# A change to a kernel

A Trainium2 kernel in raw Bass. Each change is traced through the code before it is run; then its result is given, and at the end why.

## The inputs

From the reference program:

~~~python
D_MODEL = 1024
BATCH = 1
SEQ = 256
DEPTH = 2
DEC_BATCH = 8
DEC_SEQ = 1
PAST_LEN = 2048
PAGE_SIZE = 128
N_MIXERS = 2
N_RET_LAYERS = (DEPTH + 1) // 2
N_GLA_LAYERS = DEPTH // 2
RET_HEADS = 4
RET_DK = D_MODEL // RET_HEADS
RET_DV = 2 * RET_DK
RET_CHUNK = 64
ROPE_BASE = 10000.0
GLA_HEADS = 4
GLA_DK = D_MODEL // (2 * GLA_HEADS)
GLA_DV = D_MODEL // GLA_HEADS
GLA_RANK = 16
GLA_TAU = 16.0
GLA_CHUNK = 16
N_EXPERTS = 64
TOP_K = 8
N_GROUPS = 8
TOPK_GROUPS = 4
D_EXPERT = D_MODEL // 4
D_SHARED = D_EXPERT
ROUTED_SCALE = 2.5
MOE_BLOCK = 128
EPS = 1e-6
kernel_name = "hybrid_retnet_gla_moe_adaln_step"
_drawn_inputs = setup_inputs
def setup_inputs(seed: int = 0) -> dict:
    key = jax.random.key(seed)
    ks = iter(jax.random.split(key, 40))
    def nrm(shape, scale):
        return jax.random.normal(next(ks), shape, jnp.float32) * scale
    def gain(shape):
        return 1.0 + nrm(shape, 0.02)
    D = D_MODEL
    ret_w = 2 * RET_HEADS * RET_DK + 2 * RET_HEADS * RET_DV
    gla_w = 2 * GLA_HEADS * GLA_DK + 2 * GLA_HEADS * GLA_DV
    return {
        "x_prompt": nrm((BATCH, SEQ, D), 1.0),
        "x_sample": nrm((DEC_BATCH, DEC_SEQ, D), 1.0),
        "state_ret": nrm((N_RET_LAYERS, DEC_BATCH, RET_HEADS, RET_DK, RET_DV), 0.1),
        "state_gla": nrm((N_GLA_LAYERS, DEC_BATCH, GLA_HEADS, GLA_DK, GLA_DV), 0.1),
        "c_prompt": nrm((BATCH, D), 1.0),
        "c_sample": nrm((DEC_BATCH, D), 1.0),
        "ret_w_in": nrm((N_RET_LAYERS, D, ret_w), D ** -0.5),
        "ret_norm_g": gain((N_RET_LAYERS, RET_HEADS * RET_DV)),
        "ret_w_out": nrm((N_RET_LAYERS, RET_HEADS * RET_DV, D), (RET_HEADS * RET_DV) ** -0.5),
        "gla_w_in": nrm((N_GLA_LAYERS, D, gla_w), D ** -0.5),
        "gla_w_a1": nrm((N_GLA_LAYERS, D, GLA_RANK), D ** -0.5),
        "gla_w_a2": nrm((N_GLA_LAYERS, GLA_RANK, GLA_HEADS * GLA_DK), GLA_RANK ** -0.5),
        "gla_b_a": nrm((N_GLA_LAYERS, GLA_HEADS * GLA_DK), 0.1),
        "gla_norm_g": gain((N_GLA_LAYERS, GLA_HEADS * GLA_DV)),
        "gla_w_out": nrm((N_GLA_LAYERS, GLA_HEADS * GLA_DV, D), (GLA_HEADS * GLA_DV) ** -0.5),
        "ada_w": nrm((DEPTH, D, 6 * D), 0.5 * D ** -0.5),
        "ada_b": nrm((DEPTH, 6 * D), 0.02),
        "norm_mix_g": gain((DEPTH, D)),
        "norm_ffn_g": gain((DEPTH, D)),
        "moe_w_router": nrm((DEPTH, D, N_EXPERTS), D ** -0.5),
        "moe_router_bias": nrm((DEPTH, N_EXPERTS), 0.01),
        "moe_w_gate": nrm((DEPTH, N_EXPERTS, D, D_EXPERT), D ** -0.5),
        "moe_w_up": nrm((DEPTH, N_EXPERTS, D, D_EXPERT), D ** -0.5),
        "moe_w_down": nrm((DEPTH, N_EXPERTS, D_EXPERT, D), D_EXPERT ** -0.5),
        "sh_w_gate": nrm((DEPTH, D, D_SHARED), D ** -0.5),
        "sh_w_up": nrm((DEPTH, D, D_SHARED), D ** -0.5),
        "sh_w_down": nrm((DEPTH, D_SHARED, D), D_SHARED ** -0.5),
        "final_norm_g": gain((D,)),
    }
def setup_inputs(seed=0):
    import zlib
    import numpy as np
    out = dict(_drawn_inputs(seed))
    spreads = {}
    factors = {'ret_norm_g': 2.702, 'gla_norm_g': 5.946, 'final_norm_g': 3.088}
    for name, (base, spread) in spreads.items():
        noise = np.random.default_rng([zlib.crc32(name.encode()), seed]).standard_normal(out[name].shape)
        drawn = base * np.exp(spread * noise) if base else spread * noise
        out[name] = __import__('jax').numpy.asarray(drawn.astype(out[name].dtype))
    for name, factor in factors.items():
        out[name] = (out[name] * factor).astype(out[name].dtype)
    return out
~~~

## The kernel

This version passes the check below. Parts that the changes do not touch are left out, as marked.

~~~python
import concourse.bass as bass
import numpy as np
from concourse import mybir
from contextlib import ExitStack
F32 = mybir.dt.float32
BF16 = mybir.dt.bfloat16
I32 = mybir.dt.int32
ALU = mybir.AluOpType
ACT = mybir.ActivationFunctionType
AX = mybir.AxisListType
P = 128
D = 1024
DC = D // P
TP = 256
NS = 8
T = TP + NS
# ... lines 17 to 20 left out
RH, RDK, RDV = 4, 256, 512
GH, GDK, GDV = 4, 128, 256
# ... lines 23 to 33 left out
RING = 12
# ... lines 35 to 72 left out
GAMMA = [float(1.0 - 2.0 ** (-5.0 - h)) for h in range(RH)]
class Chain:
    def __init__(self, sem):
        self.sem, self.n = sem, 0
    def link(self, eng, ins):
        self.n += 1
        ins.then_inc(self.sem, 1)
        eng.wait_ge(self.sem, self.n)
class Core:
    pass
def build(nc, inp, out, dbg=None):
    ctx = ExitStack()
    with ctx:
        k = Core()
        k.nc, k.inp, k.out = nc, inp, out
        def sb(name, cols, dt=F32, parts=P):
            return ctx.enter_context(nc.sbuf_tensor(name, [parts, cols], dt))
        k.persistent = [nc.alloc_semaphore(name=n) for n in
# ... lines 91 to 97 stand in the diff
        k.sem = lambda name: k.mine.append(nc.alloc_semaphore(name=name)) or k.mine[-1]
        k.ring = sb("ring", RING * SLOT)
        k.tab = sb("tab", TABW)
        k.x = sb("xT", DC * T)[:, :].rearrange("p (c t) -> p c t", c=DC)
        k.h = sb("hT", DC * T)[:, :].rearrange("p (c t) -> p c t", c=DC)
        k.mod = sb("mod", DEPTH * 48 * NCOND)[:, :].rearrange("p (l g c s) -> p l g c s", l=DEPTH, g=6, c=DC)
        k.gain = sb("gain", DEPTH * 2 * DC * NCOND)[:, :].rearrange("p (l n c s) -> p l n c s", l=DEPTH, n=2, c=DC)
        k.vec = sb("vec", 164)
        k.rstd = sb("rstd", RH * T)
        k.size = 19800
        k.scratch = sb("scratch", k.size)
        k.ps = ctx.enter_context(nc.psum_tensor("ps", [P, 8, 512], F32))
        k.y = nc.dram_tensor("expert_rows", (NE * CAP + XBP * CAP, D), F32, kind="Internal").ap()
        k.const = lambda name: k.tab[:, TAB[name][0]:TAB[name][1]]
        k.ident = k.const("ident")
# ... lines 113 to 115 left out
        k.ret_g = k.vec[:, 128:144]
        k.gla_g = k.vec[:, 144:152]
        k.fin_g = k.vec[:, 152:160]
        k.b_a = k.vec[:, 160:164]
        k.ring_full, k.ring_free = k.persistent[0:RING], k.persistent[RING:2 * RING]
        k.plan, k.issued = plan_loads(inp), 0
        k.stage = {}
        for n, (what, _) in enumerate(k.plan):
# ... lines 124 to 148 left out
        def _(pool):
            for s in k.mine:
                pool.sem_clear(s)
# ... lines 152 to 154 left out
def dump(k):
    nc, s = k.nc, k.sem("dumped")
    with nc.Block() as block:
        @block.sync
        def _(sp):
            sp.dma_start(k.out["dbg_x"], k.x.rearrange("p c t -> p (c t)")).then_inc(s, 16)
            sp.dma_start(k.out["dbg_h"], k.h.rearrange("p c t -> p (c t)")).then_inc(s, 16)
            sp.dma_start(k.out["dbg_mod"], k.mod.rearrange("p l g c s -> p (l g c s)")).then_inc(s, 16)
            sp.wait_ge(s, 48)
def plan_loads(inp):
    plan = []
    def columns(what, w, width):
        kc, n = w.shape[0] // P, w.shape[1] // width
# ... lines 168 to 177 left out
    for layer in range(DEPTH):
# ... lines 179 to 188 left out
def slot(k, n, inner):
    s = n % RING
    return k.ring[:, s * SLOT:(s + 1) * SLOT].rearrange("p (k n) -> p k n", n=inner)
def load_until(k, sp, last):
    while k.issued < min(last, len(k.plan)):
        n = k.issued
        src = k.plan[n][1]
        if n >= RING:
            sp.wait_ge(k.ring_free[n % RING], n // RING)
        sp.dma_start(slot(k, n, src.shape[2]), src).then_inc(k.ring_full[n % RING], 16)
        k.issued += 1
def wait_slot(k, pe, n):
    pe.wait_ge(k.ring_full[n % RING], 16 * (n // RING + 1))
def wait_used(k, eng, n):
    eng.wait_ge(k.ring_free[n % RING], n // RING + 1)
def setup(k):
    nc, inp = k.nc, k.inp
    s_tab, s_in, s_cond = k.sem("tables_loaded"), k.sem("inputs_loaded"), k.sem("cond_loaded")
    s_silu, s_tr, s_cp = k.sem("cond_silu"), k.sem("inputs_transposed"), k.sem("transposed_copied")
    sc = k.scratch
    xn = sc[:, 0:TT * D].rearrange("p (t d) -> p t d", t=TT)
    vn = sc[:, 3072:3072 + 2 * P].rearrange("p (t d) -> p t d", t=2)
    cn = sc[0:NCOND, 3400:3400 + D]
    k.condT = sc[:, 5000:5000 + DC * 32].rearrange("p (c s) -> p c s", c=DC)
    with nc.Block() as block:
        @block.sync
        def _(sp):
# ... lines 216 to 221 left out
            at = 0
# ... lines 223 to 231 left out
        def _(act):
            act.wait_ge(s_cond, 32)
            nc.scalar.activation(cn, cn, ACT.Silu).then_inc(s_silu, 1)
# ... lines 235 to 254 left out
        def _(v):
            k.dve.link(v, nc.vector.memset(k.condT, 0.0))
            v.wait_ge(s_tr, 1)
            nc.vector.tensor_copy(k.condT[:, :, 0:NCOND], k.ps[:, 0, 0:DC * NCOND].rearrange("p (c s) -> p c s", c=DC))\
                .then_inc(s_cp, 1)
            v.wait_ge(s_tr, 2)
            nc.vector.tensor_copy(k.vec[:, :], k.ps[:, 1, 0:164]).then_inc(s_cp, 1)
            for c in range(DC):
                v.wait_ge(s_tr, 3 + c)
                nc.vector.tensor_copy(k.x[:, c, :], k.ps[:, 2 + c % 2, 0:T]).then_inc(s_cp, 1)
def conditioning(k):
    nc = k.nc
    n0, rounds, groups = k.stage["ada"], 4, RING // 4
    s_mod, s_row, s_tr, s_out = (k.sem(f"mod_{n}") for n in ("products", "rows_out", "transposed", "out"))
    rows = k.scratch[:, 6000:6000 + groups * 256].rearrange("p (g n) -> p g n", g=groups)
    mod = k.mod.rearrange("p l g c s -> p (l g c) s")
    with nc.Block() as block:
        @block.sync
        def _(sp):
            load_until(k, sp, n0 + RING * rounds + RING)
        @block.tensor
        def _(pe):
            with pe.Fori(0, rounds) as r:
                for g in range(groups):
# ... lines 279 to 281 left out
                    for c in range(DC):
                        for j in range(4):
# ... lines 284 to 286 left out
                            if c == DC - 1:
                                mm.then_inc(k.ring_free[4 * g + j], 1)
                    pe.wait_ge(s_row, r * groups + g + 1 + groups)
                    pe.wait_ge(s_out, r * groups + g + 1)
# ... lines 291 to 295 left out
        def _(act):
            act.sem_inc(s_row, groups)
            with act.Fori(0, rounds) as r:
                for g in range(groups):
                    for j in range(4):
                        act.wait_ge(k.ring_free[4 * g + j], r + 1)
                    nc.scalar.copy(rows[:, g], k.ps[:, g, 0:256]).then_inc(s_row, 1)
        @block.vector
        def _(v):
            v.sem_inc(s_out, groups)
            with v.Fori(0, rounds) as r:
                for g in range(groups):
# ... lines 308 to 310 left out
                    nc.vector.tensor_tensor(mod[:, to, :].rearrange("p (j m) s -> p j m s", m=2), src,
                                            k.vec[:, to].rearrange("p (j m) -> p j m", m=2).unsqueeze(3)
                                            .to_broadcast([P, 4, 2, NCOND]), ALU.add).then_inc(s_out, 1)
            v.wait_ge(s_out, groups * rounds + groups)
# ... lines 315 to 320 left out
def norm(k, layer, which, then):
    nc = k.nc
    tag = f"{layer}{which}"
    s_sq, s_sum, s_ms, s_rt = (k.sem(f"norm{tag}_{n}") for n in ("squared", "summed", "meansq", "root"))
    s_prod = k.sem(f"norm{tag}_scaled")
    sq = k.scratch[:, 0:DC * T].rearrange("p (c t) -> p c t", c=DC)
    tmp = k.scratch[:, DC * T:DC * T + T]
    root = k.scratch[:, DC * T + T:DC * T + 2 * T]
    rstd = k.rstd[:, 0:T]
    final_norm = layer == DEPTH
    with nc.Block() as block:
        @block.scalar
        def _(act):
            for c in range(DC):
                nc.scalar.activation(sq[:, c, :], k.x[:, c, :], ACT.Square).then_inc(s_sq, 1)
            act.wait_ge(s_ms, 1)
            nc.scalar.activation(root, tmp, ACT.Sqrt).then_inc(s_rt, 1)
            if not final_norm:
                for c in range(DC):
                    act.wait_ge(s_prod, c + 1)
                    nc.scalar.activation(k.h[:, c, 0:TP], k.h[:, c, 0:TP], ACT.Identity,
                                         bias=k.mod[:, layer, 3 * which, c, 0:1])
        @block.tensor
        def _(pe):
            for c in range(DC):
                pe.wait_ge(s_sq, c + 1)
                mm = nc.tensor.matmul(k.ps[:, 0, 0:T], k.ones, sq[:, c, :], start=(c == 0), stop=(c == DC - 1))
            mm.then_inc(s_sum, 1)
        @block.vector
        def _(v):
            v.wait_ge(s_sum, 1)
            nc.vector.tensor_scalar(tmp, k.ps[:, 0, 0:T], 1.0 / D, EPS, ALU.mult, ALU.add).then_inc(s_ms, 1)
            v.wait_ge(s_rt, 1)
# ... lines 354 to 359 left out
            for c in range(DC):
                nc.vector.scalar_tensor_tensor(k.h[:, c, 0:TP], k.x[:, c, 0:TP], k.gain[:, layer, which, c, 0:1],
                                               rstd[:, 0:TP], ALU.mult, ALU.mult).then_inc(s_prod, 1)
# ... lines 363 to 365 left out
            k.dve.link(v, nc.vector.tensor_tensor(hs, hs, k.gain[:, layer, which, :, 1:NCOND], ALU.mult))
            nc.vector.tensor_tensor(hs, hs, k.mod[:, layer, 3 * which, :, 1:NCOND], ALU.add)
def add_gated(k, v, chunk, psum, gate, tmp):
    nc = k.nc
    nc.vector.scalar_tensor_tensor(k.x[:, chunk, 0:TP], psum[:, 0:TP], gate[:, chunk, 0:1], k.x[:, chunk, 0:TP],
                                   ALU.mult, ALU.add)
    k.dve.link(v, nc.vector.tensor_tensor(tmp, psum[:, TP:T], gate[:, chunk, 1:NCOND], ALU.mult))
    return nc.vector.tensor_tensor(k.x[:, chunk, TP:T], tmp, k.x[:, chunk, TP:T], ALU.add)
def retention(k):
    nc, inp, out = k.nc, k.inp, k.out
    sc = k.scratch
    at = [0]
    def area(cols):
# ... lines 379 to 394 stand in the diff
    with nc.Block() as block:
        @block.sync
        def _(sp):
            load_until(k, sp, n_in + 16 + RING)
        @block.tensor
        def _(pe):
            for t in range(16):
                wait_slot(k, pe, n_in + t)
# ... lines 403 to 406 left out
                w = slot(k, n_in + t, 256)
# ... lines 408 to 411 left out
                mm.then_inc(k.ring_free[(n_in + t) % RING], 1)
        @block.vector
        def _(v):
            for t in range(8):
                wait_used(k, v, n_in + t)
                dst, scale = (q, 1.0) if t < 4 else (kk, RDK ** -0.5)
# ... lines 418 to 426 left out
        def _(act):
            for t in range(8, 16):
                wait_used(k, act, n_in + t)
                for m in range(2):
                    ins = nc.scalar.copy(vo[:, 2 * (t - 8) + m], k.ps[:, 2 * (t % 2) + m, 0:T])
                ins.then_inc(s_vc, 1)
    tr, trs, s_at, s_o, s_st = (k.sem(f"ret_{n}") for n in ("tokens_first", "keys_first", "scores", "heads", "state"))
    c_v, c_k, c_at, c_o, c_st = (k.sem(f"ret_{n}") for n in (
        "values_out", "keys_out", "scores_out", "heads_out", "state_out"))
    c_out = k.stored["ret_state_stored"]
    with nc.Block() as block:
        @block.tensor
        def _(pe):
            for h in range(RH):
# ... lines 441 to 467 left out
                if h:
                    pe.wait_ge(c_st, 2 * h - 1)
                for c in range(2):
                    if c:
                        pe.wait_ge(c_st, 2 * h + 1)
# ... lines 473 to 487 left out
        def _(act):
            for h in range(RH):
# ... lines 490 to 492 left out
                for j in range(2):
                    nc.scalar.copy(vn[:, h % 2, j, :], k.ps[:, j, :])
                nc.scalar.copy(vs[:, h * RDV:(h + 1) * RDV], k.ps[0:NS, 3, :]).then_inc(c_v, 1)
                act.wait_ge(s_o, h + 1)
                for c in range(2):
                    ins = nc.scalar.copy(vo[:, 4 * h + 2 * c:4 * h + 2 * c + 2, 0:TP],
                                         k.ps[:, 5 + c, :].rearrange("p (c t) -> p c t", c=2))
# ... lines 500 to 505 stand in the diff
                    v.wait_ge(s_st, 2 * h - 2)
                for j in range(2):
                    ins = nc.vector.tensor_scalar(kn[:, h % 2, j, :], k.ps[:, 2, j * TP:(j + 1) * TP],
                                                  k.const("kdec")[:, j * RH + h:j * RH + h + 1], None, ALU.mult)
                ins.then_inc(c_k, 1)
                v.wait_ge(s_at, h + 1)
                if h:
                    v.wait_ge(s_o, h)
                dec = k.const("decay")[:, h * TP:(h + 1) * TP]
                nc.vector.tensor_tensor(att[:, 0:TP], k.ps[:, 4, 0:TP], dec, ALU.mult)
                nc.vector.tensor_tensor(att[:, TP:TP + P], k.ps[:, 4, TP:TP + P], dec[:, 0:P],
                                        ALU.mult).then_inc(c_at, 1)
                for c in range(2):
# ... lines 519 to 571 stand in the diff
                act.wait_ge(s_bc, u + 1)
                for c in range(2):
# ... lines 574 to 597 stand in the diff
    with nc.Block() as block:
        @block.tensor
        def _(pe):
            if center:
                for h in range(heads):
                    for c in range(per):
                        mm = nc.tensor.matmul(k.ps[:, h, 0:T], k.ones, o[:, per * h + c, :], start=(c == 0),
                                              stop=(c == per - 1))
                    mm.then_inc(s_mu, 1)
            for n in range(heads * per):
                h, c = divmod(n, per)
                pe.wait_ge(s_sq, n + 1)
                mm = nc.tensor.matmul(k.ps[:, 4 + h, 0:T], k.ones, squares[:, n % 2], start=(c == 0),
                                      stop=(c == per - 1))
                mm.then_inc(s_ss, 1)
        @block.scalar
        def _(act):
            for n in range(heads * per):
                if center:
                    act.wait_ge(s_cen, n + 1)
                if n >= 2:
                    act.wait_ge(s_ss, n - 1)
                nc.scalar.activation(squares[:, n % 2], o[:, n, :], ACT.Square).then_inc(s_sq, 1)
            act.wait_ge(s_ms, heads)
            nc.scalar.activation(root[:, 1].rearrange("p h t -> p (h t)"), root[:, 0].rearrange("p h t -> p (h t)"),
                                 ACT.Sqrt).then_inc(s_rt, 1)
        @block.vector
        def _(v):
            if center:
                for n in range(heads * per):
                    v.wait_ge(s_mu, n // per + 1)
                    nc.vector.scalar_tensor_tensor(o[:, n, :], k.ps[:, n // per, 0:T], -1.0 / width, o[:, n, :],
                                                   ALU.mult, ALU.add).then_inc(s_cen, 1)
                v.wait_ge(s_cen, heads * per)
            for h in range(heads):
                v.wait_ge(s_ss, per * (h + 1))
                nc.vector.tensor_scalar(root[:, 0, h, :], k.ps[:, 4 + h, 0:T], 1.0 / width, EPS, ALU.mult,
                                        ALU.add).then_inc(s_ms, 1)
            v.wait_ge(s_rt, 1)
            k.dve.link(v, nc.vector.reciprocal(rstd.rearrange("p h t -> p (h t)"),
# ... lines 638 to 647 stand in the diff
    with nc.Block() as block:
        @block.sync
        def _(sp):
# ... lines 651 to 667 stand in the diff
                for m in range(per):
                    n = per * t + m
# ... lines 670 to 692 stand in the diff
                if n < DC - 1:
                    v.wait_ge(s_add, n + 1)
def gla(k):
    nc, inp, out = k.nc, k.inp, k.out
    sc = k.scratch
    at = [0]
    def area(cols):
        at[0] += cols
        assert at[0] <= k.size
        return sc[:, at[0] - cols:at[0]]
    q = area(GH * T).rearrange("p (c t) -> p c t", c=GH)
    kk = area(GH * T).rearrange("p (c t) -> p c t", c=GH)
    vo = area(8 * T).rearrange("p (c t) -> p c t", c=8)
    z = area(GH * T).rearrange("p (c t) -> p c t", c=GH)
    ez = area(GH * T).rearrange("p (c t) -> p c t", c=GH)
    az = area(GH * T).rearrange("p (c t) -> p c t", c=GH)
    alpha = area(GH * NS).rearrange("p (c t) -> p c t", c=GH)
    edge = area(GH * 2 * 3).rearrange("p (h j n) -> p h j n", h=GH, j=2)
    last_ = area(GH)
    qe = area(TP)
    ke = area(TP)
    q0 = area(P)
    kd = area(TP)
    fac = area(4 * TP).rearrange("p (b t) -> p b t", b=4)
    knat = area(TP).rearrange("p (j n) -> p j n", j=2)
    vn = area(2 * GDV).rearrange("p (j n) -> p j n", j=2)
    att = area(TP).rearrange("p (j n) -> p j n", j=2)
    s1 = area(GDV)
    s2 = area(2 * GDV).rearrange("p (b n) -> p b n", b=2)
# ... lines 722 to 728 stand in the diff
    n_in, n_out = k.stage["gla_in"], k.stage["gla_out"]
    s_w, s_low, s_lowc, s_z, s_zc, s_qk, s_abs, s_exp, s_ln, s_cum, s_edge, s_al = (k.sem(f"gla_{n}") for n in (
        "gate_weights", "low_rank", "low_rank_out", "logits", "logits_out", "copied", "absolute", "exp", "log",
        "cumulated", "edges", "alphas"))
    with nc.Block() as block:
        @block.sync
        def _(sp):
            sp.dma_start(a1, inp["gla_w_a1"][0].rearrange("(c p) r -> p c r", p=P)).then_inc(s_w, 16)
            sp.dma_start(a2, inp["gla_w_a2"][0]).then_inc(s_w, 16)
            load_until(k, sp, n_in + 8 + RING)
        @block.tensor
        def _(pe):
# ... lines 741 to 745 left out
            for t in range(8):
                wait_slot(k, pe, n_in + t)
# ... lines 748 to 754 left out
                mm.then_inc(k.ring_free[(n_in + t) % RING], 1)
# ... lines 756 to 763 left out
        def _(act):
# ... lines 765 to 770 left out
            for t in range(8):
                wait_used(k, act, n_in + t)
# ... lines 773 to 782 left out
                if t == 1:
                    act.wait_ge(s_abs, 1)
                    flat = lambda a: a.rearrange("p c t -> p (c t)")
                    nc.scalar.activation(flat(ez), flat(az), ACT.Exp, scale=-1.0).then_inc(s_exp, 1)
# ... lines 787 to 793 left out
        def _(v):
            link = lambda ins: k.dve.link(v, ins)
            v.wait_ge(s_zc, GH)
# ... lines 797 to 810 left out
    tv, s_f, s_e, s_kt, s_a, s_s1, s_o, s_s2 = (k.sem(f"gla_{n}") for n in (
        "tokens_first", "factors", "decayed", "keys_first", "scores", "state_mid", "heads", "state_last"))
    c_v, c_k, c_a, c_s1, c_o, c_s2 = (k.sem(f"gla_{n}") for n in (
        "values_out", "keys_out", "scores_out", "state_mid_out", "heads_out", "state_out"))
    c_out = k.stored["gla_state_stored"]
    with nc.Block() as block:
        @block.tensor
        def _(pe):
            for h in range(GH):
# ... lines 820 to 844 left out
                nc.tensor.matmul(k.ps[:, 4, 0:GDV], knat[:, 0, :], vn[:, 0, :], start=True, stop=True).then_inc(s_s1, 1)
                nc.tensor.matmul(k.ps[:, 5, 0:GDV], knat[:, 1, :], vn[:, 1, :], start=True, stop=True).then_inc(s_s2, 1)
# ... lines 847 to 857 left out
        def _(act):
            for h in range(GH):
# ... lines 860 to 869 left out
                nc.scalar.activation(fac[:, 3, 0:P], z[:, h, P:TP], ACT.Exp, scale=1.0 / TAU).then_inc(s_f, 1)
# ... lines 871 to 874 left out
                nc.scalar.copy(vs[:, h * GDV:(h + 1) * GDV], k.ps[0:NS, 1, 0:GDV]).then_inc(c_v, 1)
# ... lines 876 to 879 left out
        def _(v):
            for h in range(GH):
# ... lines 882 to 895 left out
                nc.vector.tensor_copy(s1, k.ps[:, 4, 0:GDV]).then_inc(c_s1, 1)
                v.wait_ge(c_s1, h + 1)
                v.wait_ge(s_s2, h + 1)
                if h >= 2:
                    v.wait_ge(c_out, 16 * (h - 1))
                nc.vector.scalar_tensor_tensor(s2[:, h % 2], s1, last_[:, h:h + 1], k.ps[:, 5, 0:GDV], ALU.mult,
                                               ALU.add).then_inc(c_s2, 1)
        @block.gpsimd
        def _(pool):
            for h in range(GH):
# ... lines 906 to 914 stand in the diff
            for b in range(NS):
# ... lines 916 to 926 stand in the diff
                pool.wait_ge(s_stb[b], 16 * NS // 2)
        @block.tensor
        def _(pe):
            for b in range(NS + 1):
                if b < NS:
                    for i in range(2):
                        if b >= 1:
# ... lines 934 to 947 stand in the diff
                for h in range(GH):
                    act.wait_ge(s_bc, 2 * b + h // 2 + 1)
                    if b:
# ... lines 951 to 968 stand in the diff
    s_tr, s_cp, s_st = k.sem("y_token_major"), k.sem("y_copied"), k.sem("y_stored")
    y = k.scratch[:, 0:TT * D].rearrange("p (t d) -> p t d", t=TT)
    with nc.Block() as block:
        @block.tensor
        def _(pe):
            for t, (t0, n) in enumerate(TOKENS):
                for c in range(DC):
                    mm = nc.tensor.transpose(k.ps[0:n, 2 * t + c // 4, (c % 4) * P:(c % 4 + 1) * P],
                                             k.h[:, c, t0:t0 + n], k.ident)
                mm.then_inc(s_tr, 1)
        @block.vector
        def _(v):
            for t, (_, n) in enumerate(TOKENS):
                v.wait_ge(s_tr, t + 1)
                nc.vector.tensor_copy(y[0:n, t, :], k.ps[0:n, 2 * t:2 * t + 2, :].rearrange("p b d -> p (b d)"))\
                    .then_inc(s_cp, 1)
        @block.sync
        def _(sp):
            for t, (t0, n) in enumerate(TOKENS):
                sp.wait_ge(s_cp, t + 1)
                dst = out["y_prompt"][0, t0:t0 + n] if t < 2 else out["y_sample"].rearrange("b o d -> (b o) d")
                sp.dma_start(dst, y[0:n, t, :]).then_inc(s_st, 16)
            sp.wait_ge(s_st, 16 * TT)
def experts(k, layer):
    nc, inp = k.nc, k.inp
    sc = k.scratch
    at = [0]
    def area(cols):
        at[0] += cols
        assert at[0] <= k.size, at[0]
        return sc[:, at[0] - cols:at[0]]
# ... lines 1000 to 1038 left out
    ident, ones, before, iota = k.ident, k.ones, k.const("before"), k.const("iota")
    s_w, s_log, s_sc, s_rk, s_ch, s_nat, s_natc, s_hi = (k.sem(f"{tag}_{n}") for n in (
        "router_loaded", "logits", "scores", "ranks", "chosen", "token_major", "parts", "high_part"))
    s_zero, s_clear = k.sem(f"{tag}_zeros"), k.sem(f"{tag}_rows_cleared")
    s_shs, s_shh, s_shd, s_shx, s_fill = (k.sem(f"{tag}_{n}") for n in (
        "shared_silu", "shared_hidden", "shared_down", "shared_added", "scores_filled"))
    with nc.Block() as block:
        @block.sync
        def _(sp):
            sp.dma_start(wr, inp["moe_w_router"][layer].rearrange("(c p) e -> p c e", p=P)).then_inc(s_w, 16)
            sp.dma_start(bias, inp["moe_router_bias"][layer:layer + 1, :].to_broadcast([P, NE])).then_inc(s_w, 16)
            load_until(k, sp, n_sh + 3 + RING)
            if layer == 0:
                sp.wait_ge(s_zero, 1)
                sp.dma_start(k.y[NE * CAP:, :].rearrange("(b p) d -> p b d", p=P),
                             rows.unsqueeze(1).to_broadcast([P, XBP * CAP // P, D])).then_inc(s_clear, 16)
                sp.wait_ge(s_clear, 16)
# ... lines 1056 to 1203 left out
    s_hot, s_gat, g_even, g_odd, s_gu, s_sil, s_hid, s_dn, r_even, r_odd, s_store = (k.sem(f"{tag}_{n}") for n in (
# ... lines 1205 to 1273 left out
        def _(pe):
            gather(pe, 0)
            with pe.Fori(0, ROUNDS - 1) as r:
                pe_round(pe, r, False)
            pe_round(pe, ROUNDS - 1, True)
# ... lines 1279 to 1396 left out
                    def link(ins):
                        steps[0] += 1
                        ins.then_inc(x_step, 1)
                        v.wait_ge(x_step, STEPS * b + steps[0])
# ... lines 1401 to 1440 left out
        def _(sp):
            load_until(k, sp, n_moe + ROUNDS * RING + RING)
# ... lines 1443 to 1471 left out
        def _(pool):
            pool.wait_ge(s_idx, 1)
            for i, (t, j) in enumerate(items):
                n = TOKENS[t][1]
                if i >= 3:
                    pool.wait_ge(s_use, i - 2)
                pool.indirect_dma_start(out=gath[0:n, i % 3, :], out_offset=None, in_=k.y,
                                        in_offset=bass.IndirectOffsetOnAxis(ap=row_index[0:n, t, j:j + 1], axis=0))\
                    .then_inc(k.row_fetched[i % 3], 16)
        @block.tensor
        def _(pe):
            pe.wait_ge(s_use, len(items))
            for c in range(DC):
                for t, (t0, n) in enumerate(TOKENS):
                    mm = nc.tensor.matmul(k.ps[:, c, t0:t0 + n], acc[0:n, t, c * P:(c + 1) * P], ident[0:n, 0:n],
                                          start=True, stop=True)
                mm.then_inc(s_acc, 1)
# ... lines 1489 to 1495 left out
def kernel(**inputs):
# ... lines 1497 to 1499 left out
    arrays, inp, out = {}, {}, {}
    for name in _INS + ["tables"]:
        a = np.ascontiguousarray(tables() if name == "tables" else inputs[name])
        arrays[f"in_{name}"] = a
        inp[name] = nc.dram_tensor(f"in_{name}", a.shape, mybir.dt.from_np(a.dtype), kind="ExternalInput").ap()
# ... lines 1505 to 1509 left out
~~~

## The check

Each version is built for the chip and then run in the instruction-level simulator with its race detector on. The run must end, and the outputs must be finite and agree with the reference within bounds. A version can fail by a data race, a semaphore race, a deadlock, NaN or inf, wrong values, a read of memory that it has not written, or a refusal by the build. The simulator fills memory that was never written with NaN and refuses most reads of bytes that still belong to an earlier tile. The race detector takes semaphore waits and drains, with what follows from them, as order. Queue order serves between TensorE's matmuls and transposes, except in the row-tile case below; on another engine it does not order a compute instruction's write after an earlier compute instruction's read, whatever the distance. It also counts as data races, when nothing orders them, two engines on one PSUM bank and 32-partition quadrant, reads included; two matmuls from different row tiles of one tiling mode into one bank and quadrant; and two Pool instructions in which different Q7 cores both read or both write the same 16 partitions, the cores being counted from each operand's start partition. A wait on an engine's compute instruction covers its earlier compute instructions. Most reads of SBUF or PSUM bytes last written under another tensor's name are refused, padding included.

## Change 1, to the kernel above

~~~diff
--- before.py
+++ after.py
@@ -91,7 +91,7 @@
                         [f"ring_full{s}" for s in range(RING)] + [f"ring_free{s}" for s in range(RING)]
                         + ["vector_step"]]
         k.stored = {n: nc.alloc_semaphore(name=n) for n in
-                    ["ret_state_stored"] + [f"ret_sample_state_stored{b}" for b in range(4)]
+                    ["ret_state_stored"] + [f"ret_sample_state_stored{b}" for b in range(8)]
                     + ["gla_state_stored"] + [f"gla_sample_state_stored{b}" for b in range(2)]}
         k.row_fetched = [nc.alloc_semaphore(name=f"row_fetched{b}") for b in range(3)]
         k.mine = []
@@ -379,16 +379,22 @@
         at[0] += cols
         assert at[0] <= k.size
         return sc[:, at[0] - cols:at[0]]
+    vo = area(16 * T).rearrange("p (c t) -> p c t", c=16)
+    vs = area(2048)[0:NS, :]
+    qs = area(DC * NS).rearrange("p (c s) -> p c s", c=DC)
+    ks = area(DC * NS).rearrange("p (c s) -> p c s", c=DC)
+    here = at[0]
     q = area(DC * T).rearrange("p (c t) -> p c t", c=DC)
     kk = area(DC * T).rearrange("p (c t) -> p c t", c=DC)
-    vo = area(16 * T).rearrange("p (c t) -> p c t", c=16)
-    vs = area(2048)[0:NS, :]
     vn = area(2 * 1024).rearrange("p (b j n) -> p b j n", b=2, j=2)
     kn = area(2 * 512).rearrange("p (b j n) -> p b j n", b=2, j=2)
     att = area(384)
-    st = area(4 * 1024).rearrange("p (b c n) -> p b c n", b=4, c=2)
+    sp_ = area(2 * 1024).rearrange("p (b c n) -> p b c n", b=2, c=2)
     tmp = area(4 * T).rearrange("p (b t) -> p b t", b=4)
-    outer = vn[:, 0]
+    at[0] = here
+    gate = area(16 * T).rearrange("p (c t) -> p c t", c=16)
+    st = area(8 * 1024).rearrange("p (b c n) -> p b c n", b=8, c=2)
+    qz = area(DC * NS * NS)
     n_in, n_out = k.stage["ret_in"], k.stage["ret_out"]
     cos, sin = k.const("cos"), k.const("sin")
     s_rot, s_vc = k.sem("ret_rotated"), k.sem("ret_values_copied")
@@ -500,6 +506,8 @@
                 ins.then_inc(c_o, 1)
         @block.vector
         def _(v):
+            nc.vector.tensor_copy(qs, q[:, :, TP:T])
+            nc.vector.tensor_copy(ks, kk[:, :, TP:T])
             for h in range(RH):
                 v.wait_ge(trs, h + 1)
                 if h >= 2:
@@ -519,53 +527,78 @@
                     v.wait_ge(s_st, 2 * h + c + 1)
                     if h >= 2 and c == 0:
                         v.wait_ge(c_out, 16 * (h - 1))
-                    nc.vector.tensor_copy(st[:, h % 2, c, :], k.ps[:, 7, :]).then_inc(c_st, 1)
+                    nc.vector.tensor_copy(sp_[:, h % 2, c, :], k.ps[:, 7, :]).then_inc(c_st, 1)
         @block.gpsimd
         def _(pool):
             for h in range(RH):
                 pool.wait_ge(c_st, 2 * h + 2)
                 pool.dma_start(out["ret_prompt"][0, 0, h].rearrange("(c p) n -> p c n", p=P),
-                               st[:, h % 2]).then_inc(c_out, 16)
+                               sp_[:, h % 2]).then_inc(c_out, 16)
                 pool.wait_ge(c_out, 16 * (h + 1))
-    s_bc, s_out, s_new, s_q = (k.sem(f"ret_sample_{n}") for n in ("values_spread", "outer", "state_new", "read"))
-    s_ldb = [k.sem(f"ret_sample_state_loaded{b}") for b in range(4)]
-    s_stb = [k.stored[f"ret_sample_state_stored{b}"] for b in range(4)]
+    s_bc, s_out, s_new, s_q, s_sil, s_cm, s_or, s_ot = (k.sem(f"ret_sample_{n}") for n in (
+        "values_spread", "outer", "state_new", "read", "gate_silu", "compacted", "rows_out", "rows_transposed"))
+    s_ldb = [k.sem(f"ret_sample_state_loaded{b}") for b in range(8)]
+    s_stb = [k.stored[f"ret_sample_state_stored{b}"] for b in range(8)]
     units = [(b, h) for b in range(NS) for h in range(RH)]
+    n_gate = n_in + 16
+    outer = k.rstd[:, 0:1024].rearrange("p (b n) -> p b n", b=2)
+    orow = k.rstd[:, 0:512]
+    qz4 = qz.rearrange("p (c b s) -> p c b s", c=DC, b=NS)
     with nc.Block() as block:
         @block.sync
         def _(sp):
             for u, (b, h) in enumerate(units):
-                if u >= 4:
-                    sp.wait_ge(s_stb[u % 4], 16 * (u // 4))
-                sp.dma_start(st[:, u % 4], inp["state_ret"][0, b, h].rearrange("(c p) n -> p c n", p=P))\
-                    .then_inc(s_ldb[u % 4], 16)
+                if u >= 8:
+                    sp.wait_ge(s_stb[u % 8], 16 * (u // 8))
+                sp.dma_start(st[:, u % 8], inp["state_ret"][0, b, h].rearrange("(c p) n -> p c n", p=P))\
+                    .then_inc(s_ldb[u % 8], 16)
+                if u % 4 == 3 and u >= 7:
+                    load_until(k, sp, n_gate + (u - 7) // 4 + RING)
         @block.gpsimd
         def _(pool):
             for u, (b, h) in enumerate(units):
                 pool.wait_ge(s_new, 2 * u + 2)
-                pool.wait_ge(s_q, u + 1)
-                pool.dma_start(out["ret_sample"][0, b, h].rearrange("(c p) n -> p c n", p=P), st[:, u % 4])\
-                    .then_inc(s_stb[u % 4], 16)
-            for b in range(4):
-                pool.wait_ge(s_stb[b], 16 * len(units) // 4)
+                pool.dma_start(out["ret_sample"][0, b, h].rearrange("(c p) n -> p c n", p=P), st[:, u % 8])\
+                    .then_inc(s_stb[u % 8], 16)
+            for b in range(8):
+                pool.wait_ge(s_stb[b], 16 * len(units) // 8)
         @block.tensor
         def _(pe):
-            for u in range(len(units) + 1):
-                if u < len(units):
-                    b, h = units[u]
-                    if u >= 2:
-                        pe.wait_ge(s_out, 2 * (u - 1))
-                    nc.tensor.matmul(k.ps[:, u % 2, :], k.ident[0:NS, b:b + 1].to_broadcast([NS, P]),
-                                     vs[:, h * RDV:(h + 1) * RDV], start=True, stop=True).then_inc(s_bc, 1)
-                if u >= 1:
-                    b, h = units[u - 1]
-                    pe.wait_ge(s_new, 2 * u)
-                    for cc in range(4):
-                        col = (4 * h + cc) * NS + b
-                        for c in range(2):
-                            mm = nc.tensor.matmul(k.ps[:, 2, col:col + 1], st[:, (u - 1) % 4, c, cc * P:(cc + 1) * P],
-                                                  q[:, 2 * h + c, TP + b:TP + b + 1], start=(c == 0), stop=(c == 1))
-                    mm.then_inc(s_q, 1)
+            def read(b):
+                for h in range(RH):
+                    pe.wait_ge(s_new, 2 * (RH * b + h) + 2)
+                for c in range(2):
+                    for h in range(RH):
+                        mm = nc.tensor.matmul(k.ps[32 * h:32 * h + NS, 2, :], qz4[:, 2 * h + c, b, :],
+                                              st[:, (RH * b + h) % 8, c, :], start=(b == 0 and c == 0),
+                                              stop=(b == NS - 1 and c == 1))
+                mm.then_inc(s_q, 1)
+            for u, (b, h) in enumerate(units):
+                if u >= 2:
+                    pe.wait_ge(s_out, 2 * (u - 1))
+                nc.tensor.matmul(k.ps[:, u % 2, :], k.ident[0:NS, b:b + 1].to_broadcast([NS, P]),
+                                 vs[:, h * RDV:(h + 1) * RDV], start=True, stop=True).then_inc(s_bc, 1)
+                if u % 2:
+                    n = u // 2
+                    if n % 2 == 0:
+                        wait_slot(k, pe, n_gate + n // 2)
+                    if n >= 4:
+                        pe.wait_ge(s_sil, n - 3)
+                    w = slot(k, n_gate + n // 2, 256)
+                    for c in range(DC):
+                        mm = nc.tensor.matmul(k.ps[:, 4 + n % 4, 0:T], w[:, c, (n % 2) * P:(n % 2 + 1) * P],
+                                              k.h[:, c, :], start=(c == 0), stop=(c == DC - 1))
+                    if n % 2:
+                        mm.then_inc(k.ring_free[(n_gate + n // 2) % RING], 1)
+                if b and h == 1:
+                    if b == 1:
+                        pe.wait_ge(s_cm, 2)
+                    read(b - 1)
+            read(NS - 1)
+            pe.wait_ge(s_or, RH)
+            for c in range(4):
+                mm = nc.tensor.transpose(k.ps[:, 3, c * P:(c + 1) * P], orow[:, c * P:(c + 1) * P], k.ident)
+            mm.then_inc(s_ot, 1)
         @block.scalar
         def _(act):
             for u, (b, h) in enumerate(units):
@@ -574,24 +607,41 @@
                     if u >= 1:
                         act.wait_ge(s_new, 2 * (u - 1) + c + 1)
                     nc.scalar.activation(outer[:, c, :], k.ps[:, u % 2, :], ACT.Copy,
-                                         scale=kk[:, 2 * h + c, TP + b:TP + b + 1]).then_inc(s_out, 1)
+                                         scale=ks[:, 2 * h + c, b:b + 1]).then_inc(s_out, 1)
+                if u % 4 == 3:
+                    wait_used(k, act, n_gate + u // 4)
+                    for n in (u // 2 - 1, u // 2):
+                        nc.scalar.activation(gate[:, n], k.ps[:, 4 + n % 4, 0:T], ACT.Silu).then_inc(s_sil, 1)
         @block.vector
         def _(v):
+            nc.vector.memset(qz, 0.0).then_inc(s_cm, 1)
+            v.wait_ge(s_cm, 1)
+            diagonal = qz.rearrange("p (c n) -> p c n", c=DC)[:, :, 0:NS * NS:NS + 1]
+            nc.vector.tensor_copy(diagonal, qs).then_inc(s_cm, 1)
             for u, (b, h) in enumerate(units):
-                v.wait_ge(s_ldb[u % 4], 16 * (u // 4 + 1))
+                v.wait_ge(s_ldb[u % 8], 16 * (u // 8 + 1))
+                if u >= 8:
+                    v.wait_ge(s_q, (u - 8) // 4 + 1)
                 for c in range(2):
                     v.wait_ge(s_out, 2 * u + c + 1)
-                    nc.vector.scalar_tensor_tensor(st[:, u % 4, c, :], st[:, u % 4, c, :], GAMMA[h], outer[:, c, :],
+                    nc.vector.scalar_tensor_tensor(st[:, u % 8, c, :], st[:, u % 8, c, :], GAMMA[h], outer[:, c, :],
                                                    ALU.mult, ALU.add).then_inc(s_new, 1)
-            v.wait_ge(s_q, len(units))
-            nc.vector.tensor_copy(vo[:, :, TP:T], k.ps[:, 2, 0:16 * NS].rearrange("p (c t) -> p c t", c=16))
-    head_norm(k, "ret", vo, 4, RH, k.ret_g, center=True)
-    gate_and_out(k, "ret", vo, n_in + 16, 8, n_out, 128, 16, 0, tmp)
-def head_norm(k, tag, o, per, heads, gain, center):
+            v.wait_ge(s_new, 2 * len(units))
+            k.dve.link(v, nc.vector.memset(orow, 0.0))
+            v.wait_ge(s_q, NS)
+            for h in range(RH):
+                nc.vector.tensor_copy(orow[32 * h:32 * h + NS, :], k.ps[32 * h:32 * h + NS, 2, :]).then_inc(s_or, 1)
+            v.wait_ge(s_ot, 1)
+            for h in range(RH):
+                nc.vector.tensor_copy(vo[:, 4 * h:4 * h + 4, TP:T],
+                                      k.ps[:, 3, :].rearrange("p (c n) -> p c n", c=4)[:, :, 32 * h:32 * h + NS])
+    head_norm(k, "ret", vo, 4, RH, k.ret_g, gate, center=True)
+    project_out(k, "ret", vo, n_out, 128, 16, 0)
+def head_norm(k, tag, o, per, heads, gain, gate, center):
     nc = k.nc
     width = per * P
-    s_mu, s_cen, s_sq, s_ss, s_ms, s_rt, s_sqf = (k.sem(f"{tag}_norm_{n}") for n in (
-        "sums", "centered", "squared", "square_sums", "meansq", "root", "squares_used"))
+    s_mu, s_cen, s_sq, s_ss, s_ms, s_rt, s_sc = (k.sem(f"{tag}_norm_{n}") for n in (
+        "sums", "centered", "squared", "square_sums", "meansq", "root", "scaled"))
     root = k.scratch[:, k.size - 2 * heads * T:k.size].rearrange("p (b h t) -> p b h t", b=2, h=heads)
     squares = k.scratch[:, k.size - 2 * heads * T - 2 * T:k.size - 2 * heads * T].rearrange("p (b t) -> p b t", b=2)
     rstd = k.rstd[:, 0:heads * T].rearrange("p (h t) -> p h t", h=heads)
@@ -638,10 +688,13 @@
                                                root[:, 1].rearrange("p h t -> p (h t)")))
             for n in range(heads * per):
                 nc.vector.scalar_tensor_tensor(o[:, n, :], o[:, n, :], gain[:, n:n + 1], rstd[:, n // per, :],
-                                               ALU.mult, ALU.mult)
-def gate_and_out(k, tag, o, n_gate, gates, n_out, width, kc, layer, tmp):
+                                               ALU.mult, ALU.mult).then_inc(s_sc, 1)
+            for n in range(heads * per):
+                v.wait_ge(s_sc, n + 1)
+                nc.vector.tensor_tensor(o[:, n, :], o[:, n, :], gate[:, n, :], ALU.mult)
+def project_out(k, tag, o, n_out, width, kc, layer):
     nc = k.nc
-    s_sil, s_mul, s_add = (k.sem(f"{tag}_{n}") for n in ("gate_silu", "gated", "residual_added"))
+    s_add = k.sem(f"{tag}_residual_added")
     per = width // P
     outs = D // width
     small = k.scratch[:, k.size - NS:k.size]
@@ -651,17 +704,6 @@
             load_until(k, sp, n_out + outs + RING)
         @block.tensor
         def _(pe):
-            for t in range(gates):
-                wait_slot(k, pe, n_gate + t)
-                w = slot(k, n_gate + t, 256)
-                for m in range(2):
-                    n = 2 * t + m
-                    if n >= 4:
-                        pe.wait_ge(s_sil, n - 3)
-                    for c in range(DC):
-                        mm = nc.tensor.matmul(k.ps[:, n % 4, 0:T], w[:, c, m * P:(m + 1) * P], k.h[:, c, :],
-                                              start=(c == 0), stop=(c == DC - 1))
-                mm.then_inc(k.ring_free[(n_gate + t) % RING], 1)
             for t in range(outs):
                 wait_slot(k, pe, n_out + t)
                 w = slot(k, n_out + t, width)
@@ -670,23 +712,11 @@
                     if n >= 4:
                         pe.wait_ge(s_add, n - 3)
                     for c in range(kc):
-                        if n == 0:
-                            pe.wait_ge(s_mul, c + 1)
                         mm = nc.tensor.matmul(k.ps[:, 4 + n % 4, 0:T], w[:, c, m * P:(m + 1) * P], o[:, c, :],
                                               start=(c == 0), stop=(c == kc - 1))
                 mm.then_inc(k.ring_free[(n_out + t) % RING], 1)
-        @block.scalar
-        def _(act):
-            for n in range(2 * gates):
-                wait_used(k, act, n_gate + n // 2)
-                if n >= 4:
-                    act.wait_ge(s_mul, n - 3)
-                nc.scalar.activation(tmp[:, n % 4], k.ps[:, n % 4, 0:T], ACT.Silu).then_inc(s_sil, 1)
         @block.vector
         def _(v):
-            for n in range(2 * gates):
-                v.wait_ge(s_sil, n + 1)
-                nc.vector.tensor_tensor(o[:, n, :], o[:, n, :], tmp[:, n % 4], ALU.mult).then_inc(s_mul, 1)
             for n in range(DC):
                 wait_used(k, v, n_out + n // per)
                 add_gated(k, v, n, k.ps[:, 4 + n % 4, :], k.mod[:, layer, 2], small).then_inc(s_add, 1)
@@ -722,7 +752,8 @@
     vs = area(GH * GDV)[0:NS, :]
     st = area(2 * GH * GDV).rearrange("p (b h n) -> p b h n", b=2, h=GH)
     outer = area(GH * GDV).rearrange("p (h n) -> p h n", h=GH)
-    tmp = area(4 * T).rearrange("p (b t) -> p b t", b=4)
+    gate = area(8 * T).rearrange("p (c t) -> p c t", c=8)
+    qz = area(GH * NS * NS)
     a1 = area(DC * RANK).rearrange("p (c r) -> p c r", c=DC)
     a2 = area(GH * GDK)[0:RANK, :]
     low = area(T)[0:RANK, :]
@@ -906,9 +937,13 @@
                 pool.wait_ge(c_s2, h + 1)
                 pool.dma_start(out["gla_prompt"][0, 0, h], s2[:, h % 2]).then_inc(c_out, 16)
                 pool.wait_ge(c_out, 16 * (h + 1))
-    s_bc, s_out, s_new, s_q = (k.sem(f"gla_sample_{n}") for n in ("values_spread", "outer", "state_new", "read"))
+    s_bc, s_out, s_new, s_q, s_sil, s_cm, s_or, s_ot = (k.sem(f"gla_sample_{n}") for n in (
+        "values_spread", "outer", "state_new", "read", "gate_silu", "compacted", "rows_out", "rows_transposed"))
     s_ldb = [k.sem(f"gla_sample_state_loaded{b}") for b in range(2)]
     s_stb = [k.stored[f"gla_sample_state_stored{b}"] for b in range(2)]
+    n_gate = n_in + 8
+    orow = k.rstd[:, 0:GDV]
+    qz4 = qz.rearrange("p (h b s) -> p h b s", h=GH, b=NS)
     with nc.Block() as block:
         @block.sync
         def _(sp):
@@ -916,11 +951,12 @@
                 if b >= 2:
                     sp.wait_ge(s_stb[b % 2], 16 * (b // 2))
                 sp.dma_start(st[:, b % 2], inp["state_gla"][0, b].rearrange("h p n -> p h n")).then_inc(s_ldb[b % 2], 16)
+                if b % 2 and b >= 3:
+                    load_until(k, sp, n_gate + (b - 3) // 2 + RING)
         @block.gpsimd
         def _(pool):
             for b in range(NS):
                 pool.wait_ge(s_new, GH * (b + 1))
-                pool.wait_ge(s_q, b + 1)
                 pool.dma_start(out["gla_sample"][0, b].rearrange("h p n -> p h n"), st[:, b % 2])\
                     .then_inc(s_stb[b % 2], 16)
             for b in range(2):
@@ -934,14 +970,28 @@
                             pe.wait_ge(s_out, GH * (b - 1) + 2 * i + 2)
                         nc.tensor.matmul(k.ps[:, i, :], k.ident[0:NS, b:b + 1].to_broadcast([NS, P]),
                                          vs[:, i * 512:(i + 1) * 512], start=True, stop=True).then_inc(s_bc, 1)
+                    if b % 2 == 0:
+                        wait_slot(k, pe, n_gate + b // 2)
+                    if b >= 4:
+                        pe.wait_ge(s_sil, b - 3)
+                    w = slot(k, n_gate + b // 2, 256)
+                    for c in range(DC):
+                        mm = nc.tensor.matmul(k.ps[:, 4 + b % 4, 0:T], w[:, c, (b % 2) * P:(b % 2 + 1) * P],
+                                              k.h[:, c, :], start=(c == 0), stop=(c == DC - 1))
+                    if b % 2:
+                        mm.then_inc(k.ring_free[(n_gate + b // 2) % RING], 1)
                 if b >= 1:
+                    if b == 1:
+                        pe.wait_ge(s_cm, 2)
                     pe.wait_ge(s_new, GH * b)
                     for h in range(GH):
-                        for c in range(2):
-                            col = (2 * h + c) * NS + b - 1
-                            mm = nc.tensor.matmul(k.ps[:, 2, col:col + 1], st[:, (b - 1) % 2, h, c * P:(c + 1) * P],
-                                                  q[:, h, TP + b - 1:TP + b], start=True, stop=True)
+                        mm = nc.tensor.matmul(k.ps[32 * h:32 * h + NS, 2, 0:GDV], qz4[:, h, b - 1, :],
+                                              st[:, (b - 1) % 2, h, :], start=(b == 1), stop=(b == NS))
                     mm.then_inc(s_q, 1)
+            pe.wait_ge(s_or, GH)
+            for c in range(2):
+                mm = nc.tensor.transpose(k.ps[:, 3, c * P:(c + 1) * P], orow[:, c * P:(c + 1) * P], k.ident)
+            mm.then_inc(s_ot, 1)
         @block.scalar
         def _(act):
             for b in range(NS):
@@ -951,18 +1001,35 @@
                         act.wait_ge(s_new, GH * (b - 1) + h + 1)
                     nc.scalar.activation(outer[:, h, :], k.ps[:, h // 2, (h % 2) * GDV:(h % 2 + 1) * GDV], ACT.Copy,
                                          scale=kk[:, h, TP + b:TP + b + 1]).then_inc(s_out, 1)
+                if b % 2:
+                    wait_used(k, act, n_gate + b // 2)
+                    for n in (b - 1, b):
+                        nc.scalar.activation(gate[:, n], k.ps[:, 4 + n % 4, 0:T], ACT.Silu).then_inc(s_sil, 1)
         @block.vector
         def _(v):
+            nc.vector.memset(qz, 0.0).then_inc(s_cm, 1)
+            k.dve.link(v, nc.vector.memset(orow, 0.0))
+            v.wait_ge(s_cm, 1)
+            diagonal = qz.rearrange("p (h n) -> p h n", h=GH)[:, :, 0:NS * NS:NS + 1]
+            nc.vector.tensor_copy(diagonal, q[:, :, TP:T]).then_inc(s_cm, 1)
             for b in range(NS):
                 v.wait_ge(s_ldb[b % 2], 16 * (b // 2 + 1))
+                if b >= 2:
+                    v.wait_ge(s_q, b - 1)
                 for h in range(GH):
                     v.wait_ge(s_out, GH * b + h + 1)
                     nc.vector.scalar_tensor_tensor(st[:, b % 2, h, :], st[:, b % 2, h, :], alpha[:, h, b:b + 1],
                                                    outer[:, h, :], ALU.mult, ALU.add).then_inc(s_new, 1)
             v.wait_ge(s_q, NS)
-            nc.vector.tensor_copy(vo[:, :, TP:T], k.ps[:, 2, 0:8 * NS].rearrange("p (c t) -> p c t", c=8))
-    head_norm(k, "gla", vo, 2, GH, k.gla_g, center=False)
-    gate_and_out(k, "gla", vo, n_in + 8, 4, n_out, 256, 8, 1, tmp)
+            for h in range(GH):
+                nc.vector.tensor_copy(orow[32 * h:32 * h + NS, :], k.ps[32 * h:32 * h + NS, 2, 0:GDV])\
+                    .then_inc(s_or, 1)
+            v.wait_ge(s_ot, 1)
+            for h in range(GH):
+                nc.vector.tensor_copy(vo[:, 2 * h:2 * h + 2, TP:T],
+                                      k.ps[:, 3, 0:GDV].rearrange("p (c n) -> p c n", c=2)[:, :, 32 * h:32 * h + NS])
+    head_norm(k, "gla", vo, 2, GH, k.gla_g, gate, center=False)
+    project_out(k, "gla", vo, n_out, 256, 8, 1)
 def final(k):
     nc, out = k.nc, k.out
     norm(k, DEPTH, 0, "")
~~~

### Trace

1. The diff, in order.
   - `k.stored`: retention store semaphores go from 4 to 8.
   - `retention` areas: `vo, vs, qs, ks` come first. Then `q..tmp` and `gate, st, qz` share the columns from `here`. `st` has 8 slots, `sp_` takes the prompt state, `outer` and `orow` lie in `k.rstd`.
   - Prompt block: copies to `qs` and `ks`; `sp_` replaces `st`.
   - Retention sample block: 8 load and 8 store semaphores; the pool loses `pool.wait_ge(s_q, u + 1)`; gate products go into banks 4 to 7; `read(b)` accumulates in bank 2 by quadrant; transposes go into bank 3; Silu goes to `gate`; vector gains `qz`, a wait on `s_q`, and row copies.
   - `head_norm`: takes `gate`, adds `s_sc`, multiplies by `gate`.
   - `project_out`: loses the gate loops, `s_sil` and `s_mul`.
   - `gla`: `gate` and `qz` replace `tmp`; the sample block changes as in retention, with two slots.

2. Retention space. `vo` 16*264 = 4224, `vs` to 6272, `qs` and `ks` to 6400 = `here`. First layout: `q` 8512, `kk` 10624, `vn` 12672, `kn` 13696, `att` 14080, `sp_` 16128, `tmp` 17184. Second: `gate` 6400 to 10624, `st` to 18816, `qz` to 19328. The limit is 19800, so the asserts hold. `gate` lies exactly on `q` and `kk`. Are these still read in the sample block? Act uses `scale=ks[...]` and vector uses `qs`, so not in the printed lines. `outer` needs 1024 of the 1056 columns of `k.rstd`, which fits.

3. `qz` values. `[:, :, 0:NS * NS:NS + 1]` picks 0, 9, ..., 63, eight elements where b equals s, matching `qs` of [P, 8, 8]. The memset is waited for (`s_cm` 1) before the diagonal copy, and PE waits `s_cm` 2 at b = 1, before the first `read(0)`. Row s of the accumulation therefore receives only q_s times state s.

4. Could the four open groups in bank 2 destroy each other? Outputs start at partitions 0, 32, 64 and 96 with M = 8. The Trainium skill's PSUM page says a `first_mm` clears the bank only over the quadrants written, and that groups in different quadrants are independent. Each quadrant gets one start, at b = 0, c = 0. All matmuls have K = 128, hence one row tile. The accumulation is sound.

5. Progress. PE at u = 5 runs `read(0)`, waiting for `s_new` 8, which is units 0 to 3. Vector's unit 8 waits `s_q` 1, from that read. `read(1)` runs at u = 9 and needs `s_new` 16, units 0 to 7; vector's unit 12 waits `s_q` 2. The last, `read(7)`, follows u = 31 and needs `s_new` 64; unit 31 needs only `s_q` 6. Gate products: n = 4 at u = 9 waits `s_sil` 1, given by act at u = 3. No cycle appears here.

6. The removed pool wait. Previously the store waited `s_q`, and the load into the slot waited for the store, so a load followed PE's read. Does anything still order load u+8 after the read of unit u? Take slot 0.
   - SP at u = 8: `sp.wait_ge(s_stb[u % 8], 16 * (u // 8))`, that is `s_stb[0] >= 16`, then the DMA writes `st[:, 0]`.
   - `s_stb[0]` reaches 16 through store 0, issued after `pool.wait_ge(s_new, 2)`.
   - `s_new` 2 comes from vector's unit 0, which depends on load 0 and act's unit 0, and so on PE's u = 0 broadcast.
   - `read(0)`, on PE at u = 5, reads `st[:, 0..3]` after `s_new` 8.

   Nothing on the path to load 8 comes from `read(0)`.

7. Could another SP wait supply the order? At u = 7, `load_until(k, sp, n_gate + 0 + RING)` has the same bound as the earlier `n_in + 16 + RING`, so it issues nothing and waits for nothing. At u = 11 it waits for the release of gate tile 0, which PE gives at u = 3, before `read(0)`; that is also after loads 8 to 11. The vector line `v.wait_ge(s_q, (u - 8) // 4 + 1)` guards vector's in-place update, not the DMA that has already overwritten the slot. Load 8 writing slot 0 and `read(0)` reading it are therefore unordered. Loads 9 to 11 have the same gap, and so do loads 12 to 15 against `read(1)`: their stores need only `s_new`, and the tile 0 release precedes that read.

8. The end of the retention sample block. `orow` overlays `outer`; vector waits `s_new` 64 before the memset, and the last act writes to `outer` were waited for through `s_out`. The memset is linked, so the 128-partition transpose reads only written rows. PE waits `s_or` 4, and vector waits `s_ot` before reading bank 3. Gate banks 4 to 7 alternate by `s_sil` and `ring_free`. These close.

9. GLA's load and store show the same gap: load 2 waits `s_stb[0] >= 16`, store 0 waits `s_new` 4, and PE's read of slot 0 is in its b = 1 trip. SP's first `load_until` there is at b = 3, after load 2. That is a second unordered pair.

10. GLA space, now that `gate` outlives its block into `head_norm`. Sums: `q, kk, vo, z, ez, az` 7392; `alpha, edge, last_` 7452; `qe, ke, q0, kd` 8348; `fac` 9372; `knat, vn, att` 10396; `s1, s2` 11164; `vs` 12188; `st` 14236; `outer` 15260; `gate` 15260 to 17372; `qz` 17628; `low` ends at 18532. `head_norm` puts `root` at 19800 - 2112 = 17688 and `squares` at 17160 to 17688. `gate[:, 7]` is 17108 to 17372. Act's Squares into `squares[:, 0]`, 17160 to 17424, therefore overwrite columns 52 to 263 of `gate[:, 7]` before vector multiplies by it. That order is fixed through `s_ss` and `s_rt`, so the result is finite wrong values, for certain. In retention, `gate` ends at 10624, clear of `squares`.

11. `head_norm` and `project_out`. The product waits `s_sc` n + 1 before touching `o[:, n]`. PE in `project_out` lost the `s_mul` waits, but `o` is now finished in an earlier Block. The semaphore total cannot be formed from the printed lines.

12. Weighing. Two faults stand: the unordered load over PE's state read (retention first, then GLA), and the GLA overlap of `squares` on `gate[:, 7]`. The first lacks an ordering path on every schedule and occurs during the retention phase; the second would show only when outputs are compared. The forecast is that the race detector reports the DMA load into `st` against the TensorE read first.

Verdict before the run: it fails with a data race (chance of passing: 3 in 100).

### Result

The version failed with a data race.

~~~text
RaceCondition: Single-core race (core 0)
READ(scratch) without proper synchronization with prior op WRITE(scratch) that updates ret_sample_state_loaded0 to 32, but this READ only waited on ret_sample_state_loaded0 >= 16. The prior op is SDMA packets on HWDGE queue of SP (qSPDynamicHW) engines 0,1,2,3,4,5,6,7,8,9,10,11,12,13,14,15 (#97 on engine 0).
Prior Instruction I-1327 :  SP DMACopy wait:S[ret_sample_state_stored0]>=16 out=[dt.float32@scratch_set+10624:[[19800, 128], [512, 2], [1, 512]]] in=[dt.float32@in_state_ret_set+1048576:[[512, 128], [65536, 2], [1, 512]]] queue=qSPDynamicHW mode=Copy oob_is_err=True cce_op=AluOpType.bypass single_packet=False ant_dge_precooked=True  update:S[ret_sample_state_loaded0]+=16
Current Instruction I-1503 :  PE Matmult wait:S[ret_sample_state_new]>=8 out=[dt.float32@ps_set+1024:[[4096, 8], [1, 512]]] in=[dt.float32@scratch_set+10624:[[19800, 128], [1, 512]], dt.float32@scratch_set+18816:[[19800, 128], [1, 8]]] start_tensor_calc=True stop_tensor_calc=False tile_size=(128, 32) tile_position=(0, 0) 
~~~

## Trying a fix

Steps 6 and 9 found this: SP's DMA, unit 8, waits only `ret_sample_state_stored0` >= 16 and refills slot 0 at scratch column 10624, which the `read(0)` Matmult after `ret_sample_state_new` >= 8 reads. SP needs the read's count, in both mixers. Step 10's GLA overlap is mended too.

~~~diff
--- before.py
+++ after.py
@@ -551,4 +551,5 @@
                 if u >= 8:
                     sp.wait_ge(s_stb[u % 8], 16 * (u // 8))
+                    sp.wait_ge(s_q, (u - 8) // 4 + 1)
                 sp.dma_start(st[:, u % 8], inp["state_ret"][0, b, h].rearrange("(c p) n -> p c n", p=P))\
                     .then_inc(s_ldb[u % 8], 16)
@@ -752,6 +753,6 @@
     vs = area(GH * GDV)[0:NS, :]
     st = area(2 * GH * GDV).rearrange("p (b h n) -> p b h n", b=2, h=GH)
+    gate = area(8 * T).rearrange("p (c t) -> p c t", c=8)
     outer = area(GH * GDV).rearrange("p (h n) -> p h n", h=GH)
-    gate = area(8 * T).rearrange("p (c t) -> p c t", c=8)
     qz = area(GH * NS * NS)
     a1 = area(DC * RANK).rearrange("p (c r) -> p c r", c=DC)
@@ -951,4 +952,5 @@
                 if b >= 2:
                     sp.wait_ge(s_stb[b % 2], 16 * (b // 2))
+                    sp.wait_ge(s_q, b - 1)
                 sp.dma_start(st[:, b % 2], inp["state_gla"][0, b].rearrange("h p n -> p h n")).then_inc(s_ldb[b % 2], 16)
                 if b % 2 and b >= 3:
~~~

Load u now follows the read of unit u - 8, and GLA's load b follows the read of b - 2, while stores stay free of both reads. `read(0)` needs units 0 to 3 only, already loaded before unit 8, so no cycle arises. Gate in GLA moves to 14236 to 16348, below `squares` at 17160, with the total unchanged. What remains is a fault in left-out lines or in the new quadrant reads, which the first race may have hidden. Chance of passing: 86 in 100.

The patched version passed the check.

The run confirms that the patched version, not run on a chip, passes with all three hunks together. The GLA wait and the swap of `gate` and `outer` were not tested alone. The patch cures the fault. It gives up an overlap: SP, with its later ring loads, now stands behind the reads. A wait on `s_q` in pool before each store would also serve, but would hold the stores. Vector's waits on `s_q` before its in-place updates are now implied through the loads; its last one, `v.wait_ge(s_q, NS)`, is not.

## Why change 1 failed

The rule is that of the architecture page of the Trainium skill: engines run in parallel and synchronize only through semaphores. Before the change, `pool.wait_ge(s_q, u + 1)` put each store, and so the next load into its slot, behind the read. A chip could read the wrong sample's state whenever the load overtakes PE; how often is not run. The second rule, for GLA, is that `gate` must lie clear of every area written between its own writes by Silu and its last read in `head_norm`.

The trace in hindsight. The forecast was right, and by the real cause. Steps 6 and 7 decided it: the path behind the load leads back only to `s_new` 2, and the `load_until` at u = 11 comes after loads 8 to 11.

The failing result settles the retention pair only. The GLA pair of step 9 and the overlap of step 10 were never reported by a run, though both recount from the code. The patched version mends both: `sp.wait_ge(s_q, b - 1)` stands before the GLA load, and `gate` ends at 16348, below `squares` at 17160. Step 11 left the semaphore total open; the patched version adds none and was built and passed.

To carry over. When a store's wait for a buffer's reader is dropped from a load, update, read, store ring, check that the next load into the slot is still ordered after that reader; a wait before the later in-place update comes too late.
